# A change to a kernel

A Trainium2 kernel in Tile. Each change is traced through the code before it is run; then its result is given, and at the end why.

## The inputs

From the reference program:

~~~python
D_MODEL = 1024
BATCH = 1
SEQ = 128
DEPTH = 2
DEC_BATCH = 1
DEC_SEQ = 512
PAST_LEN = 128
GRID_W = 64
CHUNK = 64
H_A = 4
DK_A = 128
DV_A = 128
D_A = H_A * DV_A
H_B = 4
DK_B = 128
DV_B = 128
D_B = H_B * DV_B
D_MIX = D_A + D_B
D_FF = 2816
ROPE_BASE = 10000.0
EPS = 1e-6
GATE_FLOOR = 1e-12
IN_SIZES = [H_A * DK_A, H_A * DK_A, H_A * DK_A, D_A, D_A, H_B * DK_B, H_B * DK_B, D_B, D_B]
IN_OFFSETS = [int(v) for v in np.cumsum(IN_SIZES)[:-1]]
D_IN = int(sum(IN_SIZES))
kernel_name = "hybrid_hgrn2_retention_diffusion_step"
_drawn_inputs = setup_inputs
def setup_inputs(seed: int = 0) -> dict:
    key = jax.random.key(seed)
    ks = jax.random.split(key, 20)
    nrm = lambda k, shape, s: jax.random.normal(k, shape, jnp.float32) * s
    base_logit = jnp.log(2.0 ** (5.0 + jnp.arange(H_B, dtype=jnp.float32)) - 1.0)
    return {
        "x_prompt": nrm(ks[0], (BATCH, SEQ, D_MODEL), 1.0),
        "x_sample": nrm(ks[1], (DEC_BATCH, DEC_SEQ, D_MODEL), 1.0),
        "state_hgrn": nrm(ks[2], (DEC_BATCH, DEPTH, 2, H_A, DK_A, DV_A), 0.5),
        "state_ret": nrm(ks[3], (DEC_BATCH, DEPTH, 2, H_B, DK_B, DV_B), 0.5),
        "c": nrm(ks[4], (DEC_BATCH, D_MODEL), 1.0),
        "c_ctx": nrm(ks[5], (D_MODEL,), 1.0),
        "ada_w": nrm(ks[6], (DEPTH, D_MODEL, 6 * D_MODEL), 0.5 * D_MODEL ** -0.5),
        "ada_b": nrm(ks[7], (DEPTH, 6 * D_MODEL), 0.02),
        "norm_mix": 1.0 + nrm(ks[8], (DEPTH, D_MODEL), 0.05),
        "norm_ffn": 1.0 + nrm(ks[9], (DEPTH, D_MODEL), 0.05),
        "w_in": nrm(ks[10], (DEPTH, D_MODEL, D_IN), D_MODEL ** -0.5),
        "hgrn_lb_logits": nrm(ks[11], (DEPTH, 2, H_A * DK_A), 1.0),
        "hgrn_norm": 1.0 + nrm(ks[12], (DEPTH, D_A), 0.05),
        "ret_decay_logit": base_logit[None, None, :] + nrm(ks[13], (DEPTH, 2, H_B), 0.1),
        "ret_norm": 1.0 + nrm(ks[14], (DEPTH, D_B), 0.05),
        "w_out": nrm(ks[15], (DEPTH, D_MIX, D_MODEL), D_MIX ** -0.5),
        "w_up": nrm(ks[16], (DEPTH, D_MODEL, 2 * D_FF), D_MODEL ** -0.5),
        "w_down": nrm(ks[17], (DEPTH, D_FF, D_MODEL), D_FF ** -0.5),
        "norm_final": 1.0 + nrm(ks[18], (D_MODEL,), 0.05),
    }
def setup_inputs(seed=0):
    import zlib
    import numpy as np
    out = dict(_drawn_inputs(seed))
    spreads = {}
    factors = {'state_hgrn': 8.0, 'hgrn_norm': 5.598, 'ret_norm': 5.716, 'norm_ffn': 3.683}
    for name, (base, spread) in spreads.items():
        noise = np.random.default_rng([zlib.crc32(name.encode()), seed]).standard_normal(out[name].shape)
        drawn = base * np.exp(spread * noise) if base else spread * noise
        out[name] = __import__('jax').numpy.asarray(drawn.astype(out[name].dtype))
    for name, factor in factors.items():
        out[name] = (out[name] * factor).astype(out[name].dtype)
    return out
~~~

## The kernel

This version passes the check below. Parts that the changes do not touch are left out, as marked.

~~~python
import math
from contextlib import ExitStack
import numpy as np
import concourse.bass as bass
import concourse.tile as tile
from concourse import mybir
from concourse._compat import with_exitstack
F32 = mybir.dt.float32
F32R = mybir.dt.float32r
I32 = mybir.dt.int32
AF = mybir.ActivationFunctionType
ALU = mybir.AluOpType
AX = mybir.AxisListType
P = 128
DM = 1024
KT = DM // P
NT = 5
TOK = NT * P
HALF = TOK // 2
DEPTH = 2
NH = 4
DIN = 9 * 512
DFF = 2816
NF = DFF // P
EPS = 1e-6
FLOOR = 1e-12
OFF = {n: i * 512 for i, n in enumerate(["qa", "zf", "zb", "ia", "ga", "qb", "kb", "vb", "gb"])}
RAW_BUFS = 3
W_BUFS = 4
B_BUFS = 13
CH = (11, 11)
LATE = "r2"
LIM = (1, 1)
ORDER = ["h0", "a0", "h1", "b0", "r0", "h2", "r1", "a1", "b1", "r2", "h3", "r3"]
LAG = (5.3, 4.0)
ACC0 = -25.0
ACC1 = -25.0
Q_TAB = 2.6
KD = 2
FAST = (0, 1, 3)
CUT = 256
OUT_ORDER = [(2, 0), (3, 0), (2, 1), (3, 1), (2, 2), (2, 3), (2, 4), (3, 2), (3, 3), (3, 4)]
Q_SCAN = 2.65
Q_ADA = (3.0, 2.0, 4.0)
ADP_BUFS = 2
def view(t, off, dims):
    return bass.AP(t.tensor, t.offset + off, [list(t.ap[0])] + [list(d) for d in dims])
class Stream:
    def __init__(self, net, slots):
        self.net, self.slots = net, slots
        self.loaded = self.split = self.used = 0
        self.raw, self.ready = {}, {}
    def load(self):
        src, kk, nn = self.slots[self.loaded]
        raw = self.net.rawp.tile([P, 1024], F32, tag="raw", name="raw")
        self.net.nc.sync.dma_start(out=raw[:, :kk * nn].rearrange("p (k n) -> p k n", k=kk), in_=src)
        self.raw[self.loaded] = (raw, kk, nn)
        self.loaded += 1
    def cut(self):
        net, nc = self.net, self.net.nc
        raw, kk, nn = self.raw.pop(self.split)
        n = kk * nn
        hi = net.whp.tile([P, 1024], F32R, tag="wh", name="wh")
        lo = net.wlp.tile([P, 1024], F32R, tag="wl", name="wl")
        nc.scalar.copy(hi[:, :n], raw[:, :n])
        nc.vector.tensor_tensor(lo[:, :n], raw[:, :n], hi[:, :n].bitcast(F32), op=ALU.subtract)
        self.ready[self.split] = (hi[:, :n].rearrange("p (k n) -> p k n", k=kk),
                                  lo[:, :n].rearrange("p (k n) -> p k n", k=kk))
        self.split += 1
    def pump(self):
        while True:
            if self.split < self.loaded and self.split < self.used + W_BUFS:
                self.cut()
            elif self.loaded < len(self.slots) and self.loaded < self.split + RAW_BUFS:
                self.load()
            else:
                return
    def get(self, i):
        assert i < self.split, (i, self.split)
        return self.ready.pop(i)
    def take(self, n):
        return [self.get(self.used + j) for j in range(n)]
    def done(self, n=1, pump=True):
        self.used += n
        if pump:
            self.pump()
class Net:
    def __init__(self, ctx, tc, a, o):
        self.tc, self.nc, self.a, self.o = tc, tc.nc, a, o
        pool = lambda n, b, **k: ctx.enter_context(tc.tile_pool(name=n, bufs=b, **k))
# ... lines 91 to 107 left out
    def B(self, name, dt=F32):
        return self.Bp.tile([P, 1280], dt, tag="B", name=name)
    def ON(self, name, dt=F32):
        return self.onp.tile([P, 1280], dt, tag="on", name=name)
    def ps(self, name):
        return self.psp.tile([P, 1024], F32, tag="ps", name=name)
    def sm(self, name, n):
        return self.smp.tile([P, n], F32, tag="sm%d" % n, name=name)
    def run(self, main, quanta):
        for cost in main:
            self.clock += cost
            while self.pend and self.pend[0][0] <= self.clock:
                self.flush1()
            for lane, q in quanta.items():
                self.acc[lane] = self.acc.get(lane, 0.0) + cost
                while self.acc[lane] >= q:
                    self.acc[lane] -= q
                    self.step(lane)
    def step(self, lane):
        lst = self.lane[lane]
        if lst:
            try:
                next(lst[0][1])
            except StopIteration:
                self.finished.add(lst.pop(0)[0])
    def finish(self, lane, *names):
        lst = self.lane[lane]
        while any(n not in self.finished for n in names):
            self.step(lane)
    def drain(self, lane):
        lst = self.lane[lane]
        while lst:
            self.step(lane)
    def setup(self):
        nc, a = self.nc, self.a
        C = self.const
        self.x = C.tile([P, NT, DM], F32, name="x")
        self.ident = C.tile([P, P], F32, name="ident")
        self.onesr = C.tile([P, P], F32R, name="onesr")
        self.mask = C.tile([P, 5, P], I32, name="mask")
        self.rope = C.tile([P, 2, 512], F32, name="rope")
        self.ncol = C.tile([P, 8], F32, name="ncol")
        self.Dm = C.tile([P, DEPTH, NH, P], F32, name="Dm")
        self.cols = C.tile([P, 64], F32, name="cols")
        self.adab = C.tile([P, 96], F32, name="adab")
        self.lbc = C.tile([P, 2, 8], F32, name="lbc")
        self.oml = C.tile([P, 2, 8], F32, name="oml")
        self.gt = C.tile([P, 5, 16], F32, name="gt")
        self.hp = C.tile([P, 16], F32, name="hp")
        self.ep = C.tile([P, 16], F32, name="ep")
        self.ssq = C.tile([P, NT, 4], F32, name="ssq")
        self.modc = C.tile([P, DEPTH, 2, 2, 2, 8], F32, name="modc")
# ... lines 160 to 163 left out
        sr = self.B("sr", F32R)
        self.srv = sr[:, :1024].rearrange("p (k n) -> p k n", k=KT)
        nc.gpsimd.memset(self.hp, -0.5)
        nc.gpsimd.memset(sr[:, :1024].bitcast(F32), 0.0)
# ... lines 168 to 177 left out
        self.lgx = C.tile([P, 16], F32, name="lgx")
# ... lines 179 to 182 left out
        self.sTt = C.tile([P, 16], F32, name="sTt")
# ... lines 184 to 188 left out
        self.sel = C.tile([P, 2], F32, name="sel")
        nc.vector.tensor_tensor(self.sel, self.ident[:, 0:2], self.ident[:, 2:4], op=ALU.add)
    def setup_cols(self):
        nc, R1 = self.nc, self.R1
        pt = self.ps("pt")
        nc.tensor.transpose(pt[:, :64], R1[:64, :P], self.ident[:64, :64])
        nc.tensor.transpose(pt[:, 128:224], R1[:96, P:2 * P], self.ident[:96, :96])
        nc.vector.tensor_copy(self.cols, pt[:, :64])
        nc.vector.tensor_copy(self.adab, pt[:, 128:224])
    def setup_lb(self):
        nc = self.nc
        V = nc.vector
        L0, L1 = self.cols[:, 48:56], self.cols[:, 56:64]
        m = self.sm("m", 8)
        V.tensor_tensor(m, L0, L1, op=ALU.max)
        d = self.sm("d", 16)
        V.tensor_tensor(d[:, :8], L0, m, op=ALU.subtract)
        V.tensor_tensor(d[:, 8:], L1, m, op=ALU.subtract)
        e = self.sm("e", 16)
        nc.gpsimd.tensor_tensor(e, self.ep, d, op=ALU.pow)
        return lambda: self.setup_lb2(e)
    def setup_lb2(self, e):
        V = self.nc.vector
        s = self.sm("s", 8)
        V.tensor_tensor(s, e[:, :8], e[:, 8:], op=ALU.add)
        V.reciprocal(s, s)
        p = self.sm("p", 16)
        V.tensor_tensor(p[:, :8], e[:, :8], s, op=ALU.mult)
        V.tensor_tensor(p[:, 8:], e[:, 8:], s, op=ALU.mult)
        V.tensor_tensor(p[:, 8:], p[:, 8:], p[:, :8], op=ALU.add)
        for l in range(2):
            V.tensor_tensor(self.lbc[:, l], p[:, 8 * l:8 * l + 8], p[:, :8], op=ALU.subtract)
            V.tensor_scalar(self.lbc[:, l], self.lbc[:, l], 0.0, 1.0, op0=ALU.max, op1=ALU.min)
            V.tensor_scalar(self.oml[:, l], self.lbc[:, l], -1.0, 1.0, op0=ALU.mult, op1=ALU.add)
    def ret_tables(self):
        nc, a = self.nc, self.a
        V = nc.vector
        lgx, dtri = self.lgx, self.ON("dtri")
        nc.scalar.dma_start(out=dtri[:, :512], in_=a["dtri"])
        onef = self.adp.tile([P, 512], F32, tag="ad", name="onef")
# ... lines 229 to 231 left out
        nx = self.sm("nx", 16)
        self.pin(V.tensor_scalar(nx, lgx, -1.0, None, op0=ALU.mult))
        na = self.sm("na", 16)
        V.tensor_tensor(na, lgx, nx, op=ALU.min)
# ... lines 236 to 238 left out
        z = self.sm("z", 16)
        V.tensor_scalar(z, u, 2.0, None, op0=ALU.add)
        V.reciprocal(z, z)
        V.tensor_tensor(z, z, u, op=ALU.mult)
        lg = self.const.tile([P, 16], F32, name="lg")
        w = self.const.tile([P, 3, 16], F32, name="w")
        V.tensor_tensor(w[:, 0], z, z, op=ALU.mult)
        K = 9
        V.tensor_scalar(w[:, 1], w[:, 0], 1.0 / (2 * K + 1), 1.0 / (2 * K - 1), op0=ALU.mult, op1=ALU.add)
        for k in range(K - 1, 0, -1):
            V.tensor_tensor(w[:, 1], w[:, 1], w[:, 0], op=ALU.mult)
            V.tensor_scalar(w[:, 1], w[:, 1], 1.0 / (2 * k - 1), None, op0=ALU.add)
            if k % 2:
                yield
        V.tensor_tensor(w[:, 1], w[:, 1], z, op=ALU.mult)
        V.tensor_scalar(w[:, 2], nx, 0.0, None, op0=ALU.max)
        V.scalar_tensor_tensor(w[:, 1], w[:, 1], 2.0, w[:, 2], op0=ALU.mult, op1=ALU.add)
        V.tensor_scalar(lg, w[:, 1], -1.0, None, op0=ALU.mult)
        for n in range(5):
            V.tensor_scalar(self.gt[:, n], lg, self.ncol[:, n:n + 1], None, op0=ALU.mult)
        yield
        t = self.ON("dmt")
        nc.scalar.activation(self.gt, self.gt, AF.Exp)
        for l in range(DEPTH):
            for h in range(NH):
                cf, cb = l * 8 + h, l * 8 + 4 + h
# ... lines 265 to 267 left out
                V.tensor_tensor(u[:, 256:512], u[:, 0:256], dtri[:, 256:512], op=ALU.mult)
                V.tensor_tensor(self.Dm[:, l, h], u[:, 256:384], u[:, 384:512], op=ALU.add)
                yield
    def pin(self, ins):
        return self.tc.keep_in_program_order(ins)
    def load_x(self, t):
        a = self.a
        src = a["x_prompt"].rearrange("b t d -> (b t) d") if t == 0 else \
            a["x_sample"].rearrange("b (n p) d -> (b n) p d", p=P)[t - 1]
        self.nc.sync.dma_start(out=self.x[:, t], in_=src)
    def mod_fin(self, l, m):
        V = self.nc.vector
        base = 48 * l + 24 * m
        for c in range(2):
            G, S = self.modc[:, l, m, 0, c], self.modc[:, l, m, 1, c]
            V.tensor_tensor(S, S, self.adab[:, base:base + 8], op=ALU.add)
            V.tensor_tensor(G, G, self.adab[:, base + 8:base + 16], op=ALU.add)
            ng = self.cols[:, 16 * m + 8 * l:16 * m + 8 * l + 8]
            V.scalar_tensor_tensor(G, G, 1.0, ng, op0=ALU.add, op1=ALU.mult)
    def ada_first(self):
        nc, a = self.nc, self.a
        V = nc.vector
        raws, xn, rs, xt = [], {}, {}, {}
        def load(i):
            col = (1 - i % 2) * 1024 + (i // 2) * 512
            for j in range(4):
                w = self.B("adw")
                nc.sync.dma_start(out=w[:, :1024].rearrange("p (k n) -> p k n", k=2),
                                  in_=a["ada_w"][0, 2 * j * P:(2 * j + 2) * P, col:col + 512].rearrange(
                                      "(k p) n -> p k n", p=P))
                raws.append(w)
        pr, pc, row, cuts = {}, {}, {}, {}
        def cut(i, j):
            w = raws[4 * i + j]
            if i < 2 or j == 2:
                hi, lo = self.whp.tile([P, 1024], F32R, tag="wh", name="ahi"), \
                    self.wlp.tile([P, 1024], F32R, tag="wl", name="alo")
            else:
                hi, lo = self.ON("ahi", F32R)[:, :1024], self.ON("alo", F32R)[:, :1024]
            nc.scalar.copy(hi, w[:, :1024])
            V.tensor_tensor(lo, w[:, :1024], hi.bitcast(F32), op=ALU.subtract)
            cuts[i, j] = hi, lo
        def mm(i, j0, j1):
            if j0 == 0:
                pr[i] = self.ps("pr")
            for k in range(2 * j0, 2 * j1):
                sl = slice(k % 2 * 512, k % 2 * 512 + 512)
                if i in FAST:
                    for n, wv in enumerate(cuts[i, k // 2]):
                        nc.tensor.matmul(pr[i][:, :512], self.srv[:, k], wv[:, sl],
                                         start=k == 0 and n == 0, stop=k == KT - 1 and n == 1)
                else:
                    nc.tensor.matmul(pr[i][:2, :512], self.sT[:, :, k], raws[4 * i + k // 2][:, sl],
                                     start=k == 0, stop=k == KT - 1)
            if j1 == 4:
                nr = 4 if i in FAST else 2
                row[i] = self.adp.tile([P, 512], F32, tag="ad", name="row")
                nc.scalar.copy(row[i][:nr, :512], pr[i][:nr, :512])
        def rt(i):
            nr = 4 if i in FAST else 2
            pc[i] = self.ps("pc")
            for q in range(4):
                nc.tensor.matmul(pc[i][:, 2 * q:2 * q + 2], row[i][:nr, q * P:(q + 1) * P], self.sel[:nr],
                                 start=True, stop=True)
        def fin(i):
            k0 = i // 2 * 4
            dst = self.modc[:, 0, 0, i % 2, :, k0:k0 + 4]
            bias = self.adab[:, 8 * (1 - i % 2) + k0:8 * (1 - i % 2) + k0 + 4]
            V.tensor_tensor(dst, pc[i][:, :8].rearrange("p (k c) -> p c k", c=2),
                            bias.unsqueeze(1).to_broadcast([P, 2, 4]), op=ALU.add)
            if i % 2 == 0:
                V.scalar_tensor_tensor(dst, dst, 1.0, self.cols[:, k0:k0 + 4].unsqueeze(1).to_broadcast([P, 2, 4]),
                                       op0=ALU.add, op1=ALU.mult)
        def sq(t):
            xn[t] = self.ON("xn")
            self.sq(t, 0, DM, 0, xn[t])
            rs[t] = self.rstd(t, 1)
        def xs(t):
            V.tensor_scalar(xn[t][:, :DM], self.x[:, t], rs[t], None, op0=ALU.mult)
        def tr(t):
            xt[t] = self.norm_b(t, xn[t])
        def xc(t):
            pt, xt[t] = xt[t], self.B("xt")
            nc.scalar.copy(xt[t][:, :DM], pt)
        def views(t, hf):
            k0 = 4 * hf
            return (xt[t][:, :DM].rearrange("p (k n) -> p k n", k=KT)[:, k0:k0 + 4],
                    *(self.hT[:, d, k0:k0 + 4, t * P:(t + 1) * P] for d in range(2)))
        def full(t, hf, kd=KD):
            k0, c = 4 * hf, 0 if t == 0 else 1
            f, hi, lo = views(t, hf)
            G, S = (self.modc[:, 0, 0, w, c, k0:k0 + 4] for w in range(2))
            for k in range(4):
                if k >= kd:
                    nc.scalar.activation(f[:, k], f[:, k], AF.Identity, bias=S[:, k:k + 1], scale=G[:, k:k + 1])
                else:
                    V.tensor_scalar(f[:, k], f[:, k], G[:, k:k + 1], S[:, k:k + 1], op0=ALU.mult, op1=ALU.add)
        def split(t, hf):
            f, hi, lo = views(t, hf)
            nc.scalar.copy(hi, f)
            V.tensor_tensor(lo, f, hi.bitcast(F32), op=ALU.subtract)
# ... lines 369 to 443 left out
    def ada_chunk(self, l, col, alloc, sink):
        nc, a = self.nc, self.a
        acc = alloc("acc")
        for k in range(KT):
            w = self.adp.tile([P, 512], F32, tag="ad", name="adw")
# ... lines 449 to 462 left out
                def sink(acc):
                    yield
                    pc = self.ps("pc")
                    for j in range(8):
                        nc.tensor.transpose(pc[:, j * P:(j + 1) * P], acc[:, j * P:(j + 1) * P], self.ident)
                    nc.vector.tensor_reduce(self.modc[:, l, m, 1 - which, :, hf * 4:hf * 4 + 4],
                                            pc.rearrange("p (c k n) -> p c k n", c=2, k=4), axis=AX.X, op=ALU.add)
                    yield
                yield from self.ada_chunk(l, 3072 * m + which * 1024 + hf * 512, alloc, sink)
        self.mod_fin(l, m)
    def ada_gate(self, l, m, alloc, out):
# ... lines 474 to 480 left out
        for hf in range(2):
# ... lines 482 to 494 left out
            yield from self.ada_chunk(l, col0 + hf * 512, alloc, sink)
    def sq(self, t, c0, n, slot, junk):
        self.nc.scalar.activation(junk[:, :n], self.x[:, t, c0:c0 + n], AF.Square,
                                  accum_out=self.ssq[:, t, slot:slot + 1])
    def rstd(self, t, parts):
        nc = self.nc
        ss = self.ssq[:, t, 0:1]
        if parts > 1:
            tot = self.sm("tot", 1)
            nc.vector.tensor_reduce(tot, self.ssq[:, t, 0:parts], axis=AX.X, op=ALU.add)
            ss = tot
        ms = self.sm("ms", 1)
        nc.vector.tensor_scalar(ms, ss, 1.0 / DM, EPS, op0=ALU.mult, op1=ALU.add)
        rs = self.sm("rs", 1)
        nc.gpsimd.tensor_tensor(rs, ms, self.hp[:, :1], op=ALU.pow)
        return rs
    def norm_b(self, t, xn):
        pt = self.ps("pt")
        for k in range(KT):
            self.nc.tensor.transpose(pt[:, k * P:(k + 1) * P], xn[:, k * P:(k + 1) * P], self.ident)
        return pt
    def norm_c(self, t, src, l, m):
# ... lines 517 to 522 left out
        G, S = self.modc[:, l, m, 0, c], self.modc[:, l, m, 1, c]
        hi, lo = self.hT[:, 0, :, t * P:(t + 1) * P], self.hT[:, 1, :, t * P:(t + 1) * P]
# ... lines 525 to 532 left out
    def new_hT(self):
        self.hT = self.hTp.tile([P, 2, KT, TOK], F32R, tag="hT", name="hT")
    def ws(self, *evacs, mid=None, order=None):
        n = len(evacs)
        slots = [None] * n
        pss = [None] * n
        cut = CUT if mid or order else HALF
        mm = self.nc.tensor.matmul
        base = self.W.used
        def part(u, hf, k0, k1):
            hi, lo = slots[u]
            sl = slice(cut, TOK) if hf else slice(0, cut)
            o = pss[u][:, 512 - cut + sl.start:512 - cut + sl.stop]
            for k in range(k0, k1):
                h_hi, h_lo = self.hT[:, 0, k, sl], self.hT[:, 1, k, sl]
                mm(o, hi[:, k], h_hi, start=k == 0, stop=False)
                mm(o, hi[:, k], h_lo, start=False, stop=False)
                mm(o, lo[:, k], h_hi, start=False, stop=k == KT - 1)
        if order is None:
            order = [(u, hf, 4 * q, 4 * q + 4) for hf in range(2) for u in range(n) for q in range(2)]
        for i, op in enumerate(order):
            if callable(op):
                op()
                continue
            u, hf, k0, k1 = op
            while mid and hf and self.pend:
                self.flush1()
            if pss[u] is None:
                pss[u] = self.ps("gw")
                slots[u] = self.W.get(base + u)
            part(u, hf, k0, k1)
            if mid and i == 1:
                self.W.pump()
            if hf == 1 and k1 == KT:
                self.W.done()
                evacs[u](pss[u][:, 512 - cut:512 - cut + TOK].rearrange("p (a b) -> p a b", a=2))
            yield 5.1e-3 * (TOK - cut if hf else cut)
    def as_(self, ksrc, nslots, groups, evac, pump=True):
        slots = self.W.take(nslots)
        ks = [(s, j) for s, (hi, lo) in enumerate(slots) for j in range(hi.shape[1])]
        mm = self.nc.tensor.matmul
        nk = len(ks)
        for g in groups:
            ps = self.ps("ga")
            for gi, t in enumerate(g):
                o = ps[:, 256 * gi:256 * gi + 256]
                for i, (s, j) in enumerate(ks):
                    hi, lo = slots[s]
                    a_hi, a_lo = ksrc(i, t)
                    mm(o, a_hi, hi[:, j], start=i == 0, stop=False)
                    mm(o, a_hi, lo[:, j], start=False, stop=False)
                    mm(o, a_lo, hi[:, j], start=False, stop=i == nk - 1)
                    if i % 4 == 3 and i != nk - 1:
                        yield 1.31
                if gi != len(g) - 1:
                    yield 1.31
            if g is groups[-1]:
                self.W.done(nslots, pump)
            evac(g, ps)
            yield 1.31
    def h_src(self, i, t):
        return self.hT[:, 0, i, t * P:(t + 1) * P], self.hT[:, 1, i, t * P:(t + 1) * P]
    def v_unit(self, name):
        v = self.B(name)
        v5 = v.rearrange("p (t n) -> p t n", t=NT)
        def evac(g, ps):
            n = len(g)
            self.nc.scalar.copy(v5[:, g[0]:g[0] + n], ps[:, :256 * n].rearrange("p (t n) -> p t n", t=n))
        yield from self.as_(self.h_src, 2, [[0, 1, 2, 3], [4]], evac)
        return v5
    def hgrn_gemm(self, l, h, first, mid, lim):
        nc = self.nc
        st = {}
        F = st["F"] = self.B("F").rearrange("p (d t) -> p d t", d=2)
        KK = st["KK"] = self.B("KK").rearrange("p (d t) -> p d t", d=2)
        def gate(di, fd, kd):
            lb = self.lbc[:, l, 4 * di + h:4 * di + h + 1]
            om = self.oml[:, l, 4 * di + h:4 * di + h + 1]
            def evac(ps):
                v3 = lambda x: x.rearrange("p (a b) -> p a b", a=2)
                nc.scalar.activation(v3(F[:, fd]), ps, AF.Sigmoid)
                nc.scalar.activation(v3(KK[:, kd]), ps, AF.Sigmoid, scale=-1.0)
                nc.scalar.activation(F[:, fd], F[:, fd], AF.Identity, bias=lb, scale=om)
                nc.scalar.mul(KK[:, kd], KK[:, kd], om)
            return evac
# ... lines 618 to 622 left out
        QS = st["QS"] = self.B("QS").rearrange("p (d t) -> p d t", d=2)
        def evq(ps):
            q = QS[:, 0].rearrange("p (a b) -> p a b", a=2)
            nc.scalar.activation(q, ps, AF.Sigmoid)
            nc.vector.tensor_tensor(q, q, ps, op=ALU.mult)
# ... lines 628 to 631 left out
        else:
            yield from self.ws(evq)
        return st
    def hgrn_chain(self, l, h, st, vref, on):
        nc = self.nc
        V = nc.vector
        F, KK, QS = st["F"], st["KK"], st["QS"]
        V.tensor_scalar(F, F, FLOOR, None, op0=ALU.max)
        V.tensor_tensor(QS[:, 1], KK[:, 0], KK[:, 1], op=ALU.add)
        QQ = self.B("QQ").rearrange("p (d t) -> p d t", d=2)
        V.tensor_tensor(QQ, F, QS[:, 0:1].to_broadcast([P, 2, TOK]), op=ALU.mult)
        yield
        A = self.B("A")
        A5 = A[:, :TOK].rearrange("p (i t) -> p i t", i=NT)
        def lview(b):
            return [[2 * b, TOK // (2 * b)], [TOK + b, 2], [1, b]]
        def xcopy(b):
            X = self.B("X")
            xd = [[2 * b, TOK // (2 * b)], [b, 2], [1, b]]
            nc.scalar.copy(view(X, 0, xd), view(QQ, 0, lview(b)))
            nc.scalar.copy(view(X, TOK, xd), view(KK, 0, lview(b)))
            return X
        pd = self.ps("pd")
        for i in range(NT):
            nc.tensor.matmul(pd[:, i * P:(i + 1) * P], QS[:, 1, i * P:(i + 1) * P], QS[:, 0, i * P:(i + 1) * P],
                             start=True, stop=True)
        X = xcopy(1)
        nc.scalar.copy(A[:, :TOK], pd[:, :TOK])
        yield
        for lev in range(7):
# ... lines 662 to 670 left out
            if lev < 6:
                X = xcopy(2 * b)
# ... lines 673 to 675 left out
            if b < 32:
                V.copy_predicated(A5, self.mask[:, lev:lev + 1].to_broadcast([P, NT, P]), p5)
            else:
                for s0 in range(0, P, b):
                    t0 = s0 ^ b
                    nc.scalar.copy(A5[s0:s0 + b, :, t0:t0 + b], p5[s0:s0 + b, :, t0:t0 + b])
            yield
        T128 = self.smp.tile([P, 2, NT], F32, tag="t128", name="T128")
        V.tensor_copy(T128, view(F, 0, [[TOK, 2], [P, NT]]))
        S = self.B("S")
        S8 = S[:, :1024].rearrange("p (d j n) -> p d j n", d=2, j=4)
        nc.sync.dma_start(out=S8[:, :, 0], in_=self.a["state_hgrn"][0, l, :, h].rearrange("d k v -> k d v"))
        pk = self.ps("pk")
        order = [(0, 0), (0, 1), (0, 2), (0, 3), (1, 0), (1, 4), (1, 3), (1, 2)]
        for j, (d, i) in enumerate(order):
            nc.tensor.transpose(pk[:, j * P:(j + 1) * P], KK[:, d, i * P:(i + 1) * P], self.ident)
        kT = self.B("kT")
# ... lines 693 to 695 left out
        pu = self.ps("pu")
        for j, (d, i) in enumerate(order):
            nc.tensor.matmul(pu[:, j * P:(j + 1) * P], kT[:, j * P:(j + 1) * P], v5[:, i, hc:hc + P],
                             start=True, stop=True)
# ... lines 700 to 703 left out
        for i in range(NT):
            o = po[:, i * P:(i + 1) * P]
            nc.tensor.matmul(o, A5[:, i], v5[:, i, hc:hc + P], start=True, stop=i == 0)
            if i:
                nc.tensor.matmul(o, QQ[:, 1, i * P:(i + 1) * P], S8[:, 0, i - 1], start=False, stop=False)
                nc.tensor.matmul(o, QQ[:, 0, i * P:(i + 1) * P], S8[:, 1, 4 - i], start=False, stop=True)
        yield
        self.head_out(po[:, :TOK], A[:, TOK:], on, hc)
    def states(self, S, S8, pu, oname, l, h, dec):
        nc = self.nc
        for j in range(3):
            for d in range(2):
                i = (j + 1) if d == 0 else (4 - j)
                nc.vector.scalar_tensor_tensor(S8[:, d, j + 1], S8[:, d, j], dec(d, i),
                                               pu[:, (4 * d + j + 1) * P:(4 * d + j + 2) * P],
                                               op0=ALU.mult, op1=ALU.add)
        so = S[:, 1024:1280].rearrange("p (d n) -> p d n", d=2)
        nc.scalar.copy(so, pu.rearrange("p (d j n) -> p d j n", d=2, j=4)[:, :, 0])
        nc.scalar.dma_start(out=self.o[oname][0, l, :, h].rearrange("d k v -> k d v"), in_=so)
    def head_out(self, src, junk, on, hc):
        nc = self.nc
        ss = self.sm("hs", 16)
        for i in range(NT):
            nc.scalar.activation(junk[:, i * P:(i + 1) * P], src[:, i * P:(i + 1) * P], AF.Square,
                                 accum_out=ss[:, i:i + 1])
        nc.vector.tensor_scalar(ss[:, 5:10], ss[:, 0:5], 1.0 / P, EPS, op0=ALU.mult, op1=ALU.add)
        nc.gpsimd.tensor_tensor(ss[:, 10:15], ss[:, 5:10], self.hp[:, :5], op=ALU.pow)
        nc.vector.tensor_tensor(on[:, :, hc:hc + P], src.rearrange("p (i n) -> p i n", i=NT),
                                ss[:, 10:15].unsqueeze(2).to_broadcast([P, NT, P]), op=ALU.mult)
    def ret_gemm(self, l, h):
        nc = self.nc
        QR = self.B("QR").rearrange("p (d t) -> p d t", d=2)
        for d in range(2):
            def evac(ps, d=d):
                o = QR[:, d].rearrange("p (a b) -> p a b", a=2)
                if d == 0:
                    nc.scalar.copy(o, ps)
                else:
                    nc.scalar.mul(o, ps, float(np.float32(P ** -0.5)))
            yield from self.ws(evac)
        return QR
    def ret_chain(self, l, h, QR, vref, on):
        nc = self.nc
        V = nc.vector
        SW = self.B("SW")
# ... lines 749 to 756 left out
        V.tensor_tensor(sw, sw, Sb, op=ALU.mult)
        V.tensor_tensor(qs, qs, sw, op=ALU.add)
        yield
        yield
        A = self.B("Ar")
# ... lines 762 to 768 left out
        S = self.B("Sr")
# ... lines 770 to 781 left out
        pu = self.ps("pur")
        for j, (o, i) in enumerate([(0, 0), (0, 1), (0, 2), (0, 3), (4, 0), (4, 4), (4, 3), (4, 2)]):
            nc.tensor.matmul(pu[:, j * P:(j + 1) * P], kT[:, (o + i) * P:(o + i + 1) * P], v5[:, i, hc:hc + P],
                             start=True, stop=True)
        self.states(S, S8, pu, "o_ret", l, h, lambda d, i: g(4, cb if d else cf))
        pa = self.ps("pav")
        for i in range(NT):
            nc.tensor.matmul(pa[:, i * P:(i + 1) * P], A5[:, i], v5[:, i, hc:hc + P], start=True, stop=True)
        O = self.B("O")
# ... lines 791 to 794 left out
        for i in range(1, NT):
            nc.tensor.matmul(pi[:, (i - 1) * P:i * P], QR[:, 0, i * P:(i + 1) * P], S8[:, 0, i - 1],
                             start=True, stop=True)
            nc.tensor.matmul(pi[:, (i + 3) * P:(i + 4) * P], QR[:, 0, i * P:(i + 1) * P], S8[:, 1, 4 - i],
                             start=True, stop=True)
        V.scalar_tensor_tensor(O[:, P:TOK], pi[:, :512], g(0, cf), O[:, P:TOK], op0=ALU.mult, op1=ALU.add)
        V.scalar_tensor_tensor(O[:, P:TOK], pi[:, 512:], g(1, cb), O[:, P:TOK], op0=ALU.mult, op1=ALU.add)
        yield
        mu = self.sm("mu", 8)
        V.tensor_reduce(mu[:, :5], o5, axis=AX.X, op=ALU.add)
        V.tensor_scalar(mu[:, :5], mu[:, :5], 1.0 / P, None, op0=ALU.mult)
        V.tensor_tensor(o5, o5, mu[:, :5].unsqueeze(2).to_broadcast([P, NT, P]), op=ALU.subtract)
        self.head_out(O[:, :TOK], A[:, TOK:], on, hc)
    def mixer(self, l, mid):
        self.on = []
        self.g_m = []
        vr, on = {}, {}
        for i, op in enumerate(ORDER):
            k, j = op[0], int(op[1])
            if k in "ab":
                vr.setdefault(op, [None])[0] = yield from self.v_unit("v" + k)
                continue
            lim = LIM[0 if k == "h" else 1]
            nm = "ab"[k == "r"] + str(j // 2)
            vr.setdefault(nm, [None])
            if nm not in on:
                on[nm] = self.ON("on").rearrange("p (t n) -> p t n", t=NT)
            if k == "h":
                st = yield from self.hgrn_gemm(l, j, i == 0, mid, lim)
                ch = self.hgrn_chain(l, j, st, vr[nm], on[nm])
            else:
                while len(self.chains) > lim:
                    self.step("scan")
                QR = yield from self.ret_gemm(l, j)
                if l == 0:
                    self.finish("tab", "tables")
                ch = self.ret_chain(l, j, QR, vr[nm], on[nm])
            self.chains.append(((l, k, j), ch))
            if op == LATE:
                self.lanes.append(((l, "gm"), self.ada_gate(l, 0, self.B, self.g_m)))
        self.on = [on[n] for n in ("a0", "a1", "b0", "b1")]
        self.oT = [None] * KT
        for u in range(4):
            self.finish("scan", (l, "hr"[u // 2], 2 * (u % 2)), (l, "hr"[u // 2], 2 * (u % 2) + 1))
            yield from self.g_unit(l, u)
    def g_unit(self, l, u):
        nc = self.nc
        on = self.on[u]
        ot = []
        def tpose(ts):
            if not ot:
                ot.extend(self.B("oT", F32R).rearrange("p (d t) -> p d t", d=2) for _ in range(2))
                self.oT[2 * u:2 * u + 2] = ot
            pt = self.ps("pto")
            n = len(ts)
            for c in range(2):
                for j, t in enumerate(ts):
                    nc.tensor.transpose(pt[:, (c * n + j) * P:(c * n + j + 1) * P], on[:, t, c * P:(c + 1) * P],
                                        self.ident)
            for c in range(2):
                kt = 2 * u + c
                i = 32 + 4 * l + kt if kt < 4 else 40 + 4 * l + kt - 4
                gn = self.cols[:, i:i + 1]
                sl = slice(ts[0] * P, (ts[-1] + 1) * P)
                src = pt[:, c * n * P:(c + 1) * n * P]
                nc.scalar.mul(ot[c][:, 0, sl], src, gn)
                nc.vector.scalar_tensor_tensor(ot[c][:, 1, sl], src, gn, ot[c][:, 0, sl].bitcast(F32),
                                               op0=ALU.mult, op1=ALU.subtract)
        def evac(g, ps):
            n = len(g)
            sg = self.adp.tile([P, 512], F32, tag="ad", name="sg")
            nc.scalar.activation(sg[:, :256 * n], ps[:, :256 * n], AF.Silu)
            o = on[:, g[0]:g[0] + n]
            nc.vector.tensor_tensor(o, o, sg[:, :256 * n].rearrange("p (t n) -> p t n", t=n), op=ALU.mult)
            self.flushT()
            self.pendT.append(lambda: tpose(g))
        yield from self.as_(self.h_src, 2, [[0, 1], [2, 3], [4]], evac)
    def flushT(self):
        while self.pendT:
            self.pendT.pop(0)()
    def x_add(self, gates, n0, t, ps, slot):
        nc = self.nc
        g = gates[0 if t == 0 else 1][:, n0:n0 + 256]
        tmp = self.adp.tile([P, 512], F32, tag="ad", name="xa")
        nc.vector.tensor_tensor(tmp[:, :256], ps, g, op=ALU.mult)
        xs = self.x[:, t, n0:n0 + 256]
        nc.vector.tensor_tensor(xs, xs, tmp[:, :256], op=ALU.add)
        if slot is not None:
            self.sq(t, n0, 256, slot, tmp[:, 256:])
    def w_out(self, l):
        self.finish("ada", (l, "gm"))
        def src(i, t):
            return self.oT[i][:, 0, t * P:(t + 1) * P], self.oT[i][:, 1, t * P:(t + 1) * P]
        for n in range(2):
            def evac(g, ps):
                t, = g
                self.flushT()
                self.x_add(self.g_m, 256 * n, t, ps[:, :256], n)
            yield from self.as_(src, 2, [[t] for t in range(NT)], evac)
        if l == 0:
            self.finish("ada", (0, "cf"))
        self.new_hT()
        def evac2(n, t, ps):
            self.x_add(self.g_m, 256 * n, t, ps[:, :256], n)
            if n == 3:
                self.add_norm(t, l, 1)
        yield from self.as2(src, OUT_ORDER, evac2)
    def as2(self, ksrc, order, evac):
        slots = self.W.take(4)
        mm = self.nc.tensor.matmul
        for n, t in order:
            ps = self.ps("ga")
            o = ps[:, :256]
            for i in range(KT):
                hi, lo = slots[2 * (n - 2) + i // 4]
                j = i % 4
                a_hi, a_lo = ksrc(i, t)
                mm(o, a_hi, hi[:, j], start=i == 0, stop=False)
                mm(o, a_hi, lo[:, j], start=False, stop=False)
                mm(o, a_lo, hi[:, j], start=False, stop=i == KT - 1)
                if i == 3:
                    yield 1.31
            if t == NT - 1:
                self.W.done(2, n == 2)
            evac(n, t, ps)
            yield 1.31
    def add_norm(self, t, l, m):
        xn = self.ON("xn")
        nc, rs = self.nc, self.rstd(t, 4)
        nc.vector.tensor_scalar(xn[:, :DM], self.x[:, t], rs, None, op0=ALU.mult)
        self.pend.append((self.clock + LAG[m], t, xn, l, m))
    def flush1(self):
        _, t, xn, l, m = self.pend.pop(0)
        self.norm_c(t, self.norm_b(t, xn), l, m)
    def ffn(self, l, mid):
        nc = self.nc
        self.g_f = []
        self.lanes.append(((l, "gf"), self.ada_gate(l, 1, self.ON, self.g_f)))
        if l + 1 < DEPTH:
            for m in range(2):
                self.lanes.append(((l + 1, "c", m), self.ada_cols(l + 1, m, self.ON)))
        for ci, nch in enumerate(CH):
            last = ci == len(CH) - 1
            act = []
            def pair():
                st = {}
                def eg(ps):
                    st["sg"] = self.B("sgf")
                    nc.scalar.activation(st["sg"][:, :TOK].rearrange("p (a b) -> p a b", a=2), ps, AF.Silu)
                def eu(ps):
                    sg = st["sg"]
                    at = self.B("act", F32R).rearrange("p (d t) -> p d t", d=2)
                    fv = sg[:, TOK:]
                    nc.vector.tensor_tensor(fv.rearrange("p (a b) -> p a b", a=2),
                                            sg[:, :TOK].rearrange("p (a b) -> p a b", a=2), ps, op=ALU.mult)
                    nc.scalar.copy(at[:, 0], fv)
                    nc.vector.tensor_tensor(at[:, 1], fv, at[:, 0].bitcast(F32), op=ALU.subtract)
                    act.append(at)
                return eg, eu
            evs = [e for f in range(nch) for e in pair()]
            if ci == 0:
                yield from self.ws(*evs[:3], mid=mid)
                evs = evs[3:]
            for e in evs:
                yield from self.ws(e)
            def src(i, t):
                return act[i][:, 0, t * P:(t + 1) * P], act[i][:, 1, t * P:(t + 1) * P]
            if ci == 0:
                self.finish("ada", (l, "gf"))
            for n in range(4):
                fin = last and n == 3
                if fin and l + 1 < DEPTH:
                    self.drain("ada")
                    self.new_hT()
                def evac(g, ps):
                    t, = g
                    self.x_add(self.g_f, 256 * n, t, ps[:, :256], n if last else None)
                    if fin:
                        if l + 1 < DEPTH:
                            self.add_norm(t, l + 1, 0)
                        else:
                            self.final(t)
                yield from self.as_(src, -(-nch // 4), [[t] for t in range(NT)], evac,
                                    not (fin and l + 1 < DEPTH))
    def final(self, t):
        nc = self.nc
        if t == 0:
            self.nf = self.ON("nf")
            src = self.a["norm_final"]
            nc.sync.dma_start(out=self.nf[:, :DM], in_=bass.AP(src.tensor, 0, [[0, P], [1, DM]]))
        y = self.B("y")
        rs = self.rstd(t, 4)
        dst = self.a_out(t)
        step = DM if t < NT - 1 else DM // 2
        for c in range(0, DM, step):
            sl = slice(c, c + step)
            nc.vector.scalar_tensor_tensor(y[:, sl], self.x[:, t, sl], rs, self.nf[:, sl], op0=ALU.mult, op1=ALU.mult)
            nc.sync.dma_start(out=dst[:, sl], in_=y[:, sl])
    def a_out(self, t):
        if t == 0:
            return self.o["o_prompt"].rearrange("b t d -> (b t) d")
        return self.o["o_sample"].rearrange("b (n p) d -> (b n) p d", p=P)[t - 1]
    def slots(self):
        a = self.a
        out = []
        def ws(w, c):
            out.append((w[:, c:c + P].rearrange("(k p) n -> p k n", p=P), KT, P))
        def as_(w, r0, nk, c):
            for k in range(0, nk, 4):
                kk = min(4, nk - k)
                r = r0 + k * P
                out.append((w[r:r + kk * P, c:c + 256].rearrange("(k p) n -> p k n", p=P), kk, 256))
        for l in range(DEPTH):
            wi, wo, wu, wd = a["w_in"][l], a["w_out"][l], a["w_up"][l], a["w_down"][l]
            for op in ORDER:
                k, j = op[0], int(op[1])
                if k in "ab":
                    as_(wi, 0, KT, OFF["ia" if k == "a" else "vb"] + 256 * j)
                for nm in {"h": ("zf", "zb", "qa"), "r": ("qb", "kb")}.get(k, ()):
                    ws(wi, OFF[nm] + P * j)
            for u in range(4):
                as_(wi, 0, KT, OFF["gb" if u // 2 else "ga"] + 256 * (u % 2))
            for n in range(4):
                as_(wo, 0, KT, 256 * n)
            f0 = 0
            for nch in CH:
                for f in range(f0, f0 + nch):
                    ws(wu, f * P)
                    ws(wu, DFF + f * P)
                for n in range(4):
                    as_(wd, f0 * P, nch, 256 * n)
                f0 += nch
        return out
    def build(self):
        nc = self.nc
        self.W = Stream(self, self.slots())
        self.boot = ExitStack()
        self.boot.enter_context(self.tc.manual_schedule())
        self.setup()
        self.boot_order = self.ada_first()
        self.lane["tab"].append(("tables", self.ret_tables()))
        self.lanes.append(((0, "cf"), self.ada_cols(0, 1, self.ON)))
        self.acc["ada"] = ACC0
        self.acc["tab"] = ACC1
        mid = False
        for l in range(DEPTH):
            self.run(self.mixer(l, mid), {"scan": Q_SCAN, "ada": Q_ADA[0], "tab": Q_TAB})
            self.run(self.w_out(l), {"ada": Q_ADA[1]})
            self.run(self.ffn(l, True), {"ada": Q_ADA[2]})
            mid = True
@with_exitstack
def tile_backbone(ctx: ExitStack, tc: tile.TileContext, a, o):
    Net(ctx, tc, a, o).build()
_INS = ["x_prompt", "x_sample", "state_hgrn", "state_ret", "c", "c_ctx", "ada_w", "ada_b", "norm_mix", "norm_ffn",
        "w_in", "hgrn_lb_logits", "hgrn_norm", "ret_decay_logit", "ret_norm", "w_out", "w_up", "w_down", "norm_final"]
_OUTS = [("o_prompt", (1, 128, 1024)), ("o_sample", (1, 512, 1024)),
         ("o_hgrn", (1, 2, 2, 4, 128, 128)), ("o_ret", (1, 2, 2, 4, 128, 128))]
def _consts():
    f = np.float32
    i = np.arange(P)
    mask = np.zeros((P, 5, P), np.int32)
    for lev in range(5):
        b = 1 << lev
        same = (i[:, None] // (2 * b)) == (i[None, :] // (2 * b))
        opp = ((i[:, None] // b) % 2) != ((i[None, :] // b) % 2)
        mask[:, lev] = same & opp
    quarter = 32
# ... lines 1062 to 1064 left out
    for q in range(4):
        pos = (t // 64 if q < 2 else t % 64).astype(f)
        ang = (pos[None, :] * inv[:, None]).astype(f)
        rope[32 * q:32 * q + 32, 0] = np.cos(ang)
        rope[32 * q:32 * q + 32, 1] = np.sin(ang) * f(-1.0 if q % 2 == 0 else 1.0)
    d = (i[None, :] - i[:, None]).astype(f)
    dtri = np.stack([np.maximum(d, 0), np.maximum(-d, 0), (d >= 0).astype(f), (d <= 0).astype(f)], 1)
    ncol = np.zeros((P, 8), f)
    for n, v in enumerate((i + 1, P - i, P - 1 - i, i, np.full(P, P))):
        ncol[:, n] = v
    return {"ident": np.eye(P, dtype=f), "mask": mask.reshape(P, -1), "rope": rope.reshape(P, -1),
            "dtri": np.ascontiguousarray(dtri.reshape(P, -1)), "ncol": ncol}
def kernel(**inputs):
    import concourse.bacc as _bacc
    from concourse.bass_utils import run_bass_kernel_spmd as _run
    nc = _bacc.Bacc("TRN2", target_bir_lowering=False, num_devices=1)
    arrays = {n: np.ascontiguousarray(inputs[n]) for n in _INS}
    arrays.update(_consts())
    a = {n: nc.dram_tensor("in_" + n, v.shape, mybir.dt.from_np(v.dtype), kind="ExternalInput").ap()
         for n, v in arrays.items()}
    o = {n: nc.dram_tensor(n, s, F32, kind="ExternalOutput").ap() for n, s in _OUTS}
    with tile.TileContext(nc) as tc:
        tile_backbone(tc, a, o)
    r = _run(nc, [{"in_" + n: v for n, v in arrays.items()}], core_ids=[0])
    return tuple(r.results[0][n] for n, _ in _OUTS)
~~~

## The check

Each version is built for the chip and then run in the instruction-level simulator with its race detector on. The run must end, and the outputs must be finite and agree with the reference within bounds. A version can fail by a data race, a semaphore race, a deadlock, NaN or inf, wrong values, a read of memory that it has not written, or a refusal by the build. The simulator fills memory that was never written with NaN and refuses most reads of bytes that still belong to an earlier tile. Tile gives a tile its slot at its first write; tiles of one tag take their slots in the order in which the code first writes them, while other ready work may be reordered; a deadlock over slots is found when the kernel is built.

## Change 1, to the kernel above

~~~diff
--- before.py
+++ after.py
@@ -39,7 +39,6 @@
 KD = 2
 FAST = (0, 1, 3)
 CUT = 256
-OUT_ORDER = [(2, 0), (3, 0), (2, 1), (3, 1), (2, 2), (2, 3), (2, 4), (3, 2), (3, 3), (3, 4)]
 Q_SCAN = 2.65
 Q_ADA = (3.0, 2.0, 4.0)
 ADP_BUFS = 2
@@ -874,53 +873,72 @@
             self.pendT.pop(0)()
     def x_add(self, gates, n0, t, ps, slot):
         nc = self.nc
-        g = gates[0 if t == 0 else 1][:, n0:n0 + 256]
+        g = gates[0 if t == 0 else 1][:, n0:n0 + 512]
         tmp = self.adp.tile([P, 512], F32, tag="ad", name="xa")
-        nc.vector.tensor_tensor(tmp[:, :256], ps, g, op=ALU.mult)
-        xs = self.x[:, t, n0:n0 + 256]
-        nc.vector.tensor_tensor(xs, xs, tmp[:, :256], op=ALU.add)
+        nc.vector.tensor_tensor(tmp, ps, g, op=ALU.mult)
+        xs = self.x[:, t, n0:n0 + 512]
+        nc.vector.tensor_tensor(xs, xs, tmp, op=ALU.add)
         if slot is not None:
-            self.sq(t, n0, 256, slot, tmp[:, 256:])
+            self.sq(t, n0, 512, slot, tmp)
     def w_out(self, l):
         self.finish("ada", (l, "gm"))
         def src(i, t):
             return self.oT[i][:, 0, t * P:(t + 1) * P], self.oT[i][:, 1, t * P:(t + 1) * P]
-        for n in range(2):
-            def evac(g, ps):
-                t, = g
-                self.flushT()
-                self.x_add(self.g_m, 256 * n, t, ps[:, :256], n)
-            yield from self.as_(src, 2, [[t] for t in range(NT)], evac)
+        def evac(t, ps):
+            self.flushT()
+            self.x_add(self.g_m, 0, t, ps, 0)
+        yield from self.cols_512(src, KT, 0, evac)
         if l == 0:
             self.finish("ada", (0, "cf"))
         self.new_hT()
-        def evac2(n, t, ps):
-            self.x_add(self.g_m, 256 * n, t, ps[:, :256], n)
-            if n == 3:
-                self.add_norm(t, l, 1)
-        yield from self.as2(src, OUT_ORDER, evac2)
-    def as2(self, ksrc, order, evac):
-        slots = self.W.take(4)
+        def evac2(t, ps):
+            self.x_add(self.g_m, 512, t, ps, 1)
+            self.add_norm(t, l, 1)
+        yield from self.cols_512(src, KT, 4, evac2)
+    def cols_512(self, ksrc, nk, held, evac):
         mm = self.nc.tensor.matmul
-        for n, t in order:
-            ps = self.ps("ga")
-            o = ps[:, :256]
-            for i in range(KT):
-                hi, lo = slots[2 * (n - 2) + i // 4]
-                j = i % 4
+        sizes = [nk % 2] * (nk % 2) + [2] * (nk // 2)
+        pss = [None] * 3
+        def part(t, k0, slot):
+            hi, lo = slot
+            if pss[t // 2] is None:
+                pss[t // 2] = self.ps("ga")
+            o = pss[t // 2][:, t % 2 * 512:t % 2 * 512 + 512]
+            for j in range(hi.shape[1]):
+                i = k0 + j
                 a_hi, a_lo = ksrc(i, t)
                 mm(o, a_hi, hi[:, j], start=i == 0, stop=False)
                 mm(o, a_hi, lo[:, j], start=False, stop=False)
-                mm(o, a_lo, hi[:, j], start=False, stop=i == KT - 1)
-                if i == 3:
-                    yield 1.31
-            if t == NT - 1:
-                self.W.done(2, n == 2)
-            evac(n, t, ps)
-            yield 1.31
+                mm(o, a_lo, hi[:, j], start=False, stop=i == nk - 1)
+            return o, 0.68 * hi.shape[1]
+        k = 0
+        for kk in sizes[:len(sizes) - held]:
+            slot, = self.W.take(1)
+            outs = []
+            for t in range(NT):
+                o, cost = part(t, k, slot)
+                outs.append(o)
+                if t == NT - 1:
+                    self.W.done()
+                    k += kk
+                if k == nk:
+                    for u in range(NT):
+                        evac(u, outs[u])
+                yield cost
+        if not held:
+            return
+        slots = self.W.take(held)
+        for t in range(NT):
+            for i, slot in enumerate(slots):
+                o, cost = part(t, k + 2 * i, slot)
+                if t == NT - 1:
+                    self.W.done()
+                if i == held - 1:
+                    evac(t, o)
+                yield cost
     def add_norm(self, t, l, m):
         xn = self.ON("xn")
-        nc, rs = self.nc, self.rstd(t, 4)
+        nc, rs = self.nc, self.rstd(t, 2)
         nc.vector.tensor_scalar(xn[:, :DM], self.x[:, t], rs, None, op0=ALU.mult)
         self.pend.append((self.clock + LAG[m], t, xn, l, m))
     def flush1(self):
@@ -961,21 +979,19 @@
                 return act[i][:, 0, t * P:(t + 1) * P], act[i][:, 1, t * P:(t + 1) * P]
             if ci == 0:
                 self.finish("ada", (l, "gf"))
-            for n in range(4):
-                fin = last and n == 3
+            for n in range(2):
+                fin = last and n == 1
                 if fin and l + 1 < DEPTH:
                     self.drain("ada")
                     self.new_hT()
-                def evac(g, ps):
-                    t, = g
-                    self.x_add(self.g_f, 256 * n, t, ps[:, :256], n if last else None)
+                def evac(t, ps):
+                    self.x_add(self.g_f, 512 * n, t, ps, n if last else None)
                     if fin:
                         if l + 1 < DEPTH:
                             self.add_norm(t, l + 1, 0)
                         else:
                             self.final(t)
-                yield from self.as_(src, -(-nch // 4), [[t] for t in range(NT)], evac,
-                                    not (fin and l + 1 < DEPTH))
+                yield from self.cols_512(src, nch, 4 if fin else 0, evac)
     def final(self, t):
         nc = self.nc
         if t == 0:
@@ -983,7 +999,7 @@
             src = self.a["norm_final"]
             nc.sync.dma_start(out=self.nf[:, :DM], in_=bass.AP(src.tensor, 0, [[0, P], [1, DM]]))
         y = self.B("y")
-        rs = self.rstd(t, 4)
+        rs = self.rstd(t, 2)
         dst = self.a_out(t)
         step = DM if t < NT - 1 else DM // 2
         for c in range(0, DM, step):
@@ -1004,6 +1020,13 @@
                 kk = min(4, nk - k)
                 r = r0 + k * P
                 out.append((w[r:r + kk * P, c:c + 256].rearrange("(k p) n -> p k n", p=P), kk, 256))
+        def c512(w, r0, nk, c):
+            k = 0
+            while k < nk:
+                kk = 2 - (nk - k) % 2
+                r = r0 + k * P
+                out.append((w[r:r + kk * P, c:c + 512].rearrange("(k p) n -> p k n", p=P), kk, 512))
+                k += kk
         for l in range(DEPTH):
             wi, wo, wu, wd = a["w_in"][l], a["w_out"][l], a["w_up"][l], a["w_down"][l]
             for op in ORDER:
@@ -1014,15 +1037,15 @@
                     ws(wi, OFF[nm] + P * j)
             for u in range(4):
                 as_(wi, 0, KT, OFF["gb" if u // 2 else "ga"] + 256 * (u % 2))
-            for n in range(4):
-                as_(wo, 0, KT, 256 * n)
+            for n in range(2):
+                c512(wo, 0, KT, 512 * n)
             f0 = 0
             for nch in CH:
                 for f in range(f0, f0 + nch):
                     ws(wu, f * P)
                     ws(wu, DFF + f * P)
-                for n in range(4):
-                    as_(wd, f0 * P, nch, 256 * n)
+                for n in range(2):
+                    c512(wd, f0 * P, nch, 512 * n)
                 f0 += nch
         return out
     def build(self):
~~~

### Trace

1. The diff in order.
 - `OUT_ORDER` is deleted.
 - `x_add` works on 512 columns: `tmp` [P,512] tag "ad", `self.x`, gates, and `sq` with junk `tmp`.
 - `w_out` replaces `as_` for n=0,1 and `as2` by two calls of `cols_512`: (KT, held 0) and (KT, held 4). `flushT` stays in the first evac.
 - `cols_512` is new: three "ps" tiles of [P,1024], stream slots of tags wh/wl, and `W.done` per slot.
 - `rstd(t, 4)` becomes `rstd(t, 2)` in `add_norm` and `final`, reading `ssq`.
 - `ffn` goes from four n to two, held 4 if `fin`.
 - `slots()` gains `c512`, used for `wo` and `wd`.

2. `x_add`. For n=0 and 1, `n0` is 0 and 512, so `n0:n0 + 512` stays inside DM = 1024 of `self.x`. `ps` is a 512-column F32 slice, 2 KiB, one bank. `tmp` is written by the multiply, read by the add, then overwritten as junk by the ScalarE Square. That is a write after read on a tile whose dependencies Tile tracks. Only the multiply has a PSUM operand, one tensor input, on VectorE: legal.

3. `ssq`. In `w_out` slot 0 is written with n0=0 and slot 1 with n0=512. In `ffn` the slot is `n if last`, so 0 and 1. `rstd(t, 2)` reads `ssq[:, t, 0:2]` after both. For the last chunk, n=1 writes slot 1 just before `add_norm` or `final`. The mean covers all 1024 columns. Closed.

4. Stream layout against use. For nk=8, `c512` gives kk = 2 - 8%2 = 2, four slots of 2x512 = 1024 elements, the width of raw. `sizes` is [] + [2]*4. For nch=11: kk = 2 - 11%2 = 1, then 10 remain, and five slots of 2 follow. `sizes` is [1] + [2]*5. The order and count agree. The rows start at r0, and c is 0 or 512, matching `512 * n`.

5. K indices in `cols_512`. Held 0, nk=11: k is 0, 1, 3, 5, 7, 9. On the last slot i=9,10, `stop` holds at i=10. At t=4 `k` becomes 11, and the evac loop runs over u=0..4, with all five `outs` complete. For earlier t, k=9 differs from nk. Held 4, nk=11: `sizes[:2]` gives k 0 and 1, leaving k=3; the parts start at 3, 5, 7, 9. Held 4, nk=8: `sizes[:0]` is empty, and the parts start at 0, 2, 4, 6. The sums are complete.

6. PSUM accumulation. t=0 uses columns 0:512 of tile 0 and t=1 columns 512:1024, so different banks; t=4 has tile 2. Groups stay open across slots, but each bank holds one group. The Trainium skill's PSUM page says a `first_mm` clears a whole 2 KiB bank by quadrant; here the `start` of t=1 clears only its own bank. Closed.

7. Could three held tiles starve the others? A tile takes two banks, so eight banks allow at most four tiles. With three open, one remains for a lane's `pc`, `norm_b`'s `pt` or `pto`. In `ffn`, `self.ws(*evs[:3], mid=mid)` likewise holds three "gw" tiles. The number of buffers is in the left-out `__init__`. No printed line shows a cycle.

8. Stream depth. `take(4)` needs split >= used+4. `pump` cuts until split equals used + `W_BUFS` = used+4, so the assertion holds. In the held loop at t=4, slot i has its final matmuls traced by `part` before `done()`, so the cut that follows only waits for matmuls already traced. The removed `pump=False` cases now pump earlier; the later `self.W.pump()` in `ws` finds nothing to do. This alters placement, not data.

9. What wrote `oT` before `w_out` reads it? In `g_unit`, the groups are [0,1], [2,3], [4], and each evac does `self.flushT()` followed by `self.pendT.append(lambda: tpose(g))`. For u=3: evac [0,1] flushes unit 2's [4] and queues [0,1]; evac [2,3] flushes [0,1], which creates `oT[6]` and `oT[7]`; evac [4] flushes [2,3] and queues [4]. `mixer` then ends. So on entry to `w_out`, `pendT` holds `tpose([4])`, the only writer of columns 512:640 of both halves of `oT[6]` and `oT[7]`.

10. Does the new code flush it before those columns are read? Before the change, the first `as_` group was t=0, and its evac called `flushT` before any t=4 matmul. Now `flushT` still lives in `evac(t, ps)`, but with held=0 no evac runs until `k == nk`. Trips:
 - Slot 0 (k=0): t=0..4 reads i=0,1; no evac. Units 0 to 2 are complete, so i=0..5 are written.
 - Slot 2 (k=4): t=0..4 reads i=4,5; no evac.
 - Slot 3 (k=6): t=0..3 reads `oT[6]`, `oT[7]` at columns 0:512, written. At t=4, `part(4, 6, slot)` issues matmuls on `self.oT[6][:, 0, 512:640]`, `[:, 1, 512:640]`, and the same of `oT[7]`.
 - Only afterwards does `k += kk` give 8, and `evac(0, outs[0])` calls `flushT`.

11. Could something else flush in between? `flushT` is called only in the `g_unit` evac and in `w_out`'s first evac. `finish("ada", ...)` steps `ada_gate`, whose printed part has no flush, and `run` calls only `flush1` and `step`. Could Tile's ordering save the read? The read is traced before the write, so the write becomes a write after read and is held behind the matmuls. The order is fixed the wrong way round.

12. What do those bytes hold? `oT` comes from tag "B" with [P,1280] F32R; the tile was first written by `tpose([0,1])` in columns 0:256 of each half, then 256:512. Columns 512:640 and 1152:1280 of this tile have no write yet. They are either never written or an earlier B tile's bytes. Both are met at l=0 on every schedule, before any output of the layer.

13. Weighing. Slots, indices, banks and statistics hold up. The certain fault is the matmul read of t=4 in `oT[6]` and `oT[7]` ahead of the deferred `tpose([4])`. NaN or wrong sums would be its downstream effect, but the read itself comes first. A PSUM slot deadlock remains a lesser possibility. The forecast is a read of unwritten or stale bytes.

Verdict before the run: it reads memory that it has not written, or goes out of bounds (chance of passing: 4 in 100).

### Result

The version read memory that it had not written, or went out of bounds.

~~~text
RuntimeError: Attempt to read data for sbuf tensor oT_4159 (id: 406) accessed memory that's potentially conflicting with
  - hl_3888 (line 108, id: 391)
~~~

## Trying a fix

Step 10 found this fault: `oT_4159` (id 406) is read at t=4 before `tpose([4])` writes. `hl_3888` (id 391), from line 108, `return self.Bp.tile`, is the older tag "B" tile whose bytes remain. Flushing in `w_out` before the first `cols_512` writes them first.

~~~diff
--- before.py
+++ after.py
@@ -885,6 +885,6 @@
         def src(i, t):
             return self.oT[i][:, 0, t * P:(t + 1) * P], self.oT[i][:, 1, t * P:(t + 1) * P]
+        self.flushT()
         def evac(t, ps):
-            self.flushT()
             self.x_add(self.g_m, 0, t, ps, 0)
         yield from self.cols_512(src, KT, 0, evac)
~~~

`tpose([4])` is now traced ahead of every matmul of `w_out`, so columns 512:640 and 1152:1280 of both last `oT` tiles are written and the t=4 reads wait for them. Its "ps" tile comes before the three of `cols_512`, which eases PSUM. Nothing else used the deferred flush. The remaining risk is a fault that this early read hid; the counts checked show none. Chance of passing: 86 in 100.

The patched version passed the check.

The run confirms that the early flush closes the read and that nothing hidden behind it fails the check; the patched version was not run on a chip. The patch cures the fault by placing the write before its readers.

## Why change 1 failed

The deciding rule comes from the code's trace order and the message: Tile keeps the order in which a read and a write of the same bytes are traced, so a deferred writer must be called before its first reader is traced.

By that order a chip would be harmed too (not run): the t=4 sums for columns 0:512 would take stale operands. The second call, traced after the flush, reads the right bytes.

The trace in hindsight. The forecast before the run was right and for the right cause; steps 9 and 10 decided it.

Step 12 goes wrong in "before any output of the layer": `states` traces the `o_hgrn` and `o_ret` stores of l=0 inside the chains, and `mixer` finishes those chains before `g_unit`.

Step 12 left open whether the bytes were never written or an earlier tile's; the message shows an earlier tile's. Step 7 rested on the left-out pool size. The deadlock doubt of steps 7 and 13 is settled, since the failing version was built and reached the simulator, and the patched version keeps the three held tiles and passes.

To carry over. When a loop is turned from one output tile at a time to one weight slot over all tiles, find every deferred closure that an evac used to flush, and check that it is now flushed before the first matmul reading what it writes, the last tile of the last slot included.
